# A change to a kernel

A Trainium2 kernel in Tile. Each change is traced through the code before it is run; then its result is given, and at the end why.

## The inputs

From the reference program:

~~~python
D_MODEL = 1024
BATCH = 1
SEQ = 1024
DEPTH = 1
N_META = 16
BLOCK = 128
WINDOW = 128
HEAD_DIM = 64
A_HEADS = D_MODEL // 256
A_V_DIM = 2 * HEAD_DIM
A_WIDTH = A_HEADS * A_V_DIM
B_HEADS = D_MODEL // 128
B_KV_HEADS = max(1, B_HEADS // 4)
B_GROUP = B_HEADS // B_KV_HEADS
B_WIDTH = B_HEADS * HEAD_DIM
D_FF = -(-8 * D_MODEL // (3 * 256)) * 256
EPS = 1e-6
QA_W = A_HEADS * 2 * HEAD_DIM
KA_W = A_HEADS * 2 * HEAD_DIM
VA_W = A_WIDTH
QB_W = B_WIDTH
KB_W = B_KV_HEADS * HEAD_DIM
VB_W = B_KV_HEADS * HEAD_DIM
GATE_W = D_MODEL
PROJ_W = QA_W + KA_W + VA_W + QB_W + KB_W + VB_W + 2 * GATE_W
kernel_name = "hybrid_diffattn_swa_gated_encoder"
_drawn_inputs = setup_inputs
def setup_inputs(seed: int = 0) -> dict:
    key = jax.random.key(seed)
    ks = jax.random.split(key, 20)
    def w(k, shape, fan_in):
        return jax.random.normal(k, shape, jnp.float32) * (fan_in ** -0.5)
    def gain(k, shape):
        return 1.0 + 0.02 * jax.random.normal(k, shape, jnp.float32)
    return {
        "x": jax.random.normal(ks[0], (BATCH, SEQ, D_MODEL), jnp.float32),
        "meta_tokens": jax.random.normal(ks[1], (N_META, D_MODEL), jnp.float32),
        "norm_mix": gain(ks[2], (DEPTH, D_MODEL)),
        "w_in": w(ks[3], (DEPTH, D_MODEL, PROJ_W), D_MODEL),
        "lambda_q1": 0.1 * jax.random.normal(ks[4], (DEPTH, HEAD_DIM), jnp.float32),
        "lambda_k1": 0.1 * jax.random.normal(ks[5], (DEPTH, HEAD_DIM), jnp.float32),
        "lambda_q2": 0.1 * jax.random.normal(ks[6], (DEPTH, HEAD_DIM), jnp.float32),
        "lambda_k2": 0.1 * jax.random.normal(ks[7], (DEPTH, HEAD_DIM), jnp.float32),
        "subln_gain": gain(ks[8], (DEPTH, A_V_DIM)),
        "sink_logits": 0.5 * jax.random.normal(ks[9], (DEPTH, B_HEADS), jnp.float32),
        "w_branch_a": w(ks[10], (DEPTH, A_WIDTH, D_MODEL), A_WIDTH),
        "w_branch_b": w(ks[11], (DEPTH, B_WIDTH, D_MODEL), B_WIDTH),
        "w_out": w(ks[12], (DEPTH, D_MODEL, D_MODEL), D_MODEL),
        "norm_ffn": gain(ks[13], (DEPTH, D_MODEL)),
        "w_ff_gate": w(ks[14], (DEPTH, D_MODEL, D_FF), D_MODEL),
        "w_ff_up": w(ks[15], (DEPTH, D_MODEL, D_FF), D_MODEL),
        "w_ff_down": w(ks[16], (DEPTH, D_FF, D_MODEL), D_FF),
        "norm_final": gain(ks[17], (D_MODEL,)),
    }
def setup_inputs(seed=0):
    import zlib
    import numpy as np
    out = dict(_drawn_inputs(seed))
    spreads = {}
    factors = {'norm_mix': 3.231,
     'lambda_k1': 3.904,
     'lambda_q2': 4.143,
     'subln_gain': 6.242,
     'sink_logits': 64.0,
     'norm_ffn': 3.974,
     'norm_final': 8.264}
    for name, (base, spread) in spreads.items():
        noise = np.random.default_rng([zlib.crc32(name.encode()), seed]).standard_normal(out[name].shape)
        drawn = base * np.exp(spread * noise) if base else spread * noise
        out[name] = __import__('jax').numpy.asarray(drawn.astype(out[name].dtype))
    for name, factor in factors.items():
        out[name] = (out[name] * factor).astype(out[name].dtype)
    return out
~~~

## The kernel

This version passes the check below. Parts that the changes do not touch are left out, as marked.

~~~python
from contextlib import ExitStack
from itertools import chain
import concourse.bass as bass
import concourse.tile as tile
from concourse import mybir
from concourse.masks import make_identity
from concourse._compat import with_exitstack
F32 = mybir.dt.float32
F32R = mybir.dt.float32r
BF16 = mybir.dt.bfloat16
I32 = mybir.dt.int32
AF = mybir.ActivationFunctionType
ALU = mybir.AluOpType
AX = mybir.AxisListType
PSUM = bass.MemoryType.PSUM
DRAM = bass.MemoryType.DRAM
P = 128
S = 1024
D = 1024
NM = 16
L = S + NM
DC = D // P
NT = S // P
HD = 64
AH = 4
BH = 8
BG = 2
FF = 2816
NF = FF // P
EPS = 1e-6
LAMBDA_INIT = 0.2
FAR = 1e32
SC = 5
N_WAIT = 3
PP2 = 2
COMBINE_POOL = (0, 1, 2, 3)
SLOTS = "sgsgsngsgsgstntnt"
SLOTS_LAST = "sgsgsngsgsstntnt"
S_BUFS = (2, 2)
AT_BUFS = 2
G_BUFS = 3
HOLD = 36
GT_BUFS = 4
WB_BUFS = 7
G_HEAD = 10
G_FIRST = 30
QK_BUFS = 3
W_BUFS = 2
X_BUFS = 2
T_LAG = 1
V_AT = 2
E_STEPS = 1
OP_BUFS = 8
RING_RAW = 5
PAD = 96
P_BUFS = 10
S_TMP = 2
C_BUFS = 16
STAGGER = 3
LAST_V = 6
NJ = NF // 2
SCHED = dict(schedule_with_timeline_sim=True)
C_QA, C_KA, C_VA, C_QB, C_KB, C_VB, C_GA, C_GB = 0, 512, 1024, 1536, 2048, 2176, 2304, 3328
@with_exitstack
def encoder_block(ctx: ExitStack, tc: tile.TileContext, x, meta, norm_mix, w_in, lq1, lk1, lq2, lk2,
# ... lines 66 to 71 left out
    def f32(ap):
        return ap.bitcast(F32)
    def pool(name, side="left", space=None, bufs=1):
        kw = {} if space is None else {"space": space}
        if space is not DRAM:
            kw["reuse_waits"] = "tile"
        cm = tc.tile_pool(name=name, bufs=bufs, side=side, **kw)
        p = cm.__enter__()
        return p, lambda: cm.__exit__(None, None, None)
# ... lines 81 to 83 left out
    def bank(p, tag, name, bufs):
        return p.tile([P, 512], F32, tag=tag, name=name, bufs=bufs)
    qa_d = [dram.tile([2, P, S], F32, name=f"qa_d{h}") for h in range(AH)]
    ka_d = [dram.tile([2, P, L], F32, name=f"ka_d{h}") for h in range(AH)]
    va_d = [dram.tile([P, 2, 9, P], F32, name=f"va_d{h}") for h in range(AH)]
    g_d = [dram.tile([P, S], F32, name=f"g_d{i}") for i in range(16)]
    ya_d = [dram.tile([P, S], F32, name=f"ya_d{h}") for h in range(4)]
    yb_d = [dram.tile([P, S], F32, name=f"yb_d{h}") for h in range(4)]
    ident = const.tile([P, P], F32, name="ident")
    make_identity(nc, ident)
    ones = const.tile([P, 1], F32, name="ones")
    nc.gpsimd.memset(ones, 1.0)
    neg_half = const.tile([P, 4], F32, name="neg_half")
    nc.gpsimd.memset(neg_half, -0.5)
    def split(hi, lo, src, lo_eng):
        nc.scalar.activation(hi, src, AF.Copy)
        lo_eng.tensor_tensor(lo, src, f32(hi), ALU.subtract)
    def rstd_of(ss, n, parts, name):
        r = small.tile([P, 1], F32, tag="rstd", name=name)
        nc.gpsimd.tensor_scalar(r[:parts], ss, 1.0 / n, EPS, ALU.mult, ALU.add)
        nc.gpsimd.tensor_tensor(r[:parts], r[:parts], neg_half[:parts, 0:1], ALU.pow)
        return r
    def row(p, src, n, name):
        t = p.tile([P, n], F32, name=name, bufs=1)
        nc.sync.dma_start(t, src.broadcast_to([P, n]))
        return t
    def normed(p, src, parts, gain, name, tag="xn", bufs=2, on_pool=False):
        xn = p.tile([P, D], F32, tag=tag, name=f"xn_{name}", bufs=bufs)
        ss = small.tile([P, 1], F32, tag="ss", name=f"ss_{name}")
        nc.scalar.activation(xn[:parts], src, AF.Square, accum_out=ss[:parts])
        r = rstd_of(ss[:parts], D, parts, f"rstd_{name}")
        if on_pool:
            nc.gpsimd.tensor_scalar(xn[:parts], src, r[:parts], 1.0, ALU.mult, ALU.mult)
            nc.gpsimd.tensor_tensor(xn[:parts], xn[:parts], gain[:parts], ALU.mult)
        else:
            nc.vector.scalar_tensor_tensor(xn[:parts], src, r[:parts], gain[:parts], ALU.mult, ALU.mult)
        return xn
    def transposed(pp, xn, parts, hi, lo, at, name):
        for b in range(2):
            pt = pp(f"ptn_{name}_{b}").rearrange("p (c t) -> p c t", c=4)
            for c in range(4):
                k = 4 * b + c
                nc.tensor.transpose(pt[:, c, :parts], xn[:parts, k * P:(k + 1) * P], ident[:parts, :parts])
            h = hi[:, 4 * b:4 * b + 4, at:at + parts]
            nc.scalar.activation(h, pt[:, :, :parts], AF.Copy)
            nc.vector.tensor_tensor(lo[:, 4 * b:4 * b + 4, at:at + parts], pt[:, :, :parts], f32(h), ALU.subtract)
    acon, close_acon = pool("acon", "right")
    hpool, close_hpool = pool("hpool", "right")
# ... lines 132 to 135 left out
    def pp_bank(name):
        return bank(psum1, "pp", name, 3 if psum1 is not psum2 else PP2)
    hT_hi = hpool.tile([P, DC, L], F32R, name="hT_hi")
    hT_lo = hpool.tile([P, DC, L], F32R, name="hT_lo")
    Q_CHUNKS = [(0, 512), (512, 512)]
    A_CHUNKS = [(0, 352), (352, 352), (704, 336)]
    KB_CHUNKS = [(0, 256), (256, 256), (512, 256), (768, 272)]
    QB_CHUNKS = [(0, 256), (256, 256), (512, 256), (768, 256)]
    K_CHUNKS = [(0, 384), (384, 384), (768, 272)]
    queue = []
    def prep(col, name, p=None, lo_eng=None):
        w = wpool.tile([P, DC, P], F32, tag="w", name=f"w_{name}", bufs=2)
        nc.sync.dma_start(w, w_in[:, col:col + P].rearrange("(c p) n -> p c n", p=P))
        p, bufs = (p, 1) if p else (wpool, W_BUFS)
        wh = p.tile([P, DC, P], F32R, tag="wh", name=f"wh_{name}", bufs=bufs)
        wl = p.tile([P, DC, P], F32R, tag="wl", name=f"wl_{name}", bufs=bufs)
        split(wh, wl, w, lo_eng or nc.gpsimd)
        return wh, wl
    order = [C_KB, C_QB, C_VB]
    for h in range(AH):
        order += [C_QA + h * P, C_VA + h * P, C_KA + h * P]
# ... lines 157 to 160 left out
    def ensure(n):
        while order and len(prepped) < n:
            col = order.pop(0)
            prepped[col] = prep(col, f"c{col}", lo_eng=nc.vector if col == C_QB else None)
    turning_v = []
    def project_steps(col, chunks, name, evac):
        wh, wl = prepped.pop(col)
        terms = [(wh, hT_hi), (wh, hT_lo), (wl, hT_hi)]
        for at, n in chunks:
            ps = pp_bank(f"pp_{name}_{at}")
            for c in range(DC):
                for i, (a, b) in enumerate(terms):
                    nc.tensor.matmul(ps[:, :n], a[:, c, :], b[:, c, at:at + n],
                                     start=(c == 0 and i == 0), stop=(c == DC - 1 and i == 2))
                if c == DC - 1:
                    evac(ps[:, :n], at, n)
                yield
    def project(col, chunks, name, evac):
        ensure(1)
        for i, _ in enumerate(project_steps(col, chunks, name, evac)):
            if i % DC == V_AT and turning_v:
                next(turning_v[0], None)
        ensure(W_BUFS - 1)
    def evac_split(scale, consume):
        def run(ps, at, n):
            st = stage.tile([P, 2, 512], F32R, tag="qk", name="qk_stage", bufs=QK_BUFS)
            hi, lo = st[:, 0, :n], st[:, 1, :n]
            if scale is None:
                nc.scalar.activation(hi, ps, AF.Copy)
                nc.vector.tensor_tensor(lo, ps, f32(hi), ALU.subtract)
            else:
                nc.scalar.activation(hi, ps, AF.Copy, scale=scale)
                nc.vector.scalar_tensor_tensor(lo, ps, scale, f32(hi), ALU.mult, ALU.subtract)
            consume(f32(st), at, n)
        return run
    def project_v(col, name, evac):
        vt = bpool.tile([P, L + NM], F32, tag="vt", name=f"vt_{name}", bufs=1)
        project(col, K_CHUNKS, name, lambda ps, at, n: nc.scalar.copy(vt[:, at:at + n], ps))
        nc.vector.tensor_copy(vt[:, L:L + NM], vt[:, S:L])
        def turn():
            for b in range(3):
                nb = 4 if b < 2 else 1
                kp = P if b < 2 else 2 * NM
                pt = pp_bank(f"pv_{name}_{b}").rearrange("p (c t) -> p c t", c=4)
                for i in range(nb):
                    k = 4 * b + i
                    nc.tensor.transpose(pt[:kp, i, :], vt[:, k * P:k * P + kp], ident)
                evac(pt[:kp, :nb, :], 4 * b, nb, kp)
                yield
        turning_v[:] = [turn()]
    def flush_v():
        for g in turning_v:
            for _ in g:
                pass
    bpool, close_bpool = pool("bpool")
    kb = [bpool.tile([P, 2, NT, 144], F32R, name=f"kb{g}") for g in range(BG)]
    vb = [bpool.tile([P, 9, P], F32R, name=f"vb{g}") for g in range(BG)]
    mds = [bpool.tile([P, 4, P], F32, name=f"bmd{i}") for i in range(2)]
    for i in range(2):
        nc.gpsimd.memset(f32(vb[i])[:, 8, :], 0.0)
        nc.gpsimd.memset(mds[i], 0.0)
    def kb_consume(st, at, n):
        b0, nb = at // P, n // P
        for g in range(BG):
            rows = slice(64 * g, 64 * g + 64)
            for hl in range(2):
                for var, dst in ((0, slice(64 * hl, 64 * hl + 64)), (1, slice(64 - 64 * hl, 128 - 64 * hl))):
                    nc.sync.dma_start(f32(kb[g])[dst, var, b0:b0 + nb, 0:P],
                                      st[rows, hl, :nb * P].rearrange("p (b k) -> p b k", k=P))
                    if n % P:
                        nc.sync.dma_start(f32(kb[g])[dst, var, :, P:144],
                                          st[rows, hl, nb * P:n].unsqueeze(1).broadcast_to([64, NT, NM]))
    def vb_evac(pt, k0, nb, kp):
        for g in range(BG):
            src = pt[:, :, 64 * g:64 * g + 64]
            hi = vb[g][:kp, k0:k0 + nb, 0:64]
            lo = vb[g][:kp, k0:k0 + nb, 64:128]
            nc.scalar.activation(hi, src, AF.Copy)
            nc.vector.tensor_tensor(lo, src, f32(hi), ALU.subtract)
    def new_qb(g):
        return bpool.tile([P, 4, S], F32R, tag="qb", name=f"qb{g}", bufs=1)
    def qb_steps(g, qb, jj):
        j = 2 * g + jj
        def consume(st, at, n):
            for par in range(2):
                for hl in range(2):
                    nc.sync.dma_start(f32(qb)[64 * hl:64 * hl + 64, 2 * jj + par, at:at + n],
                                      st[64 * par:64 * par + 64, hl, :n])
        return project_steps(C_QB + j * P, QB_CHUNKS if j < 2 else Q_CHUNKS, f"qb{j}", evac_split(qbs[:, j:j + 1], consume))
    def project_qb(g, qb):
        for jj in range(2):
            ensure(1)
            for _ in qb_steps(g, qb, jj):
                pass
            ensure(W_BUFS - 1)
    def attend_b(g, t, qb):
        nm = f"{g}_{t}"
        b0, b1 = max(t - 1, 0), min(t + 2, NT)
        nb = b1 - b0
        W = nb * 144
        j0 = b0 - t + 1
        tb = tbx[:, j0:j0 + nb, :].rearrange("p j k -> p (j k)")
        st = bpool.tile([P, 4, 432], F32, tag="bs", name=f"bs_{nm}", bufs=2)
        mn = small.tile([P, 4], F32, tag="bmn", name=f"bmn_{nm}")
        dn = small.tile([P, 4], F32, tag="bdn", name=f"bdn_{nm}")
        es = small.tile([P, 4], F32, tag="bes", name=f"bes_{nm}")
        hs = slice(4 * g, 4 * g + 4)
        for r in range(4):
            ps = bank(psum1, "bs", f"bps_{nm}_{r}", 2)
            for v in range(2):
                nc.tensor.matmul(ps[:, :W], qb[:, r, t * P:(t + 1) * P],
                                 kb[g][:, v, b0:b1, :].rearrange("p b k -> p (b k)"), start=(v == 0), stop=(v == 1))
            nc.vector.tensor_tensor_reduce(st[:, r, :W], ps[:, :W], tb, 2.0 ** -(4 * g + r + 1), nsink[:, 4 * g + r:4 * g + r + 1],
                                           ALU.add, ALU.min, mn[:, r:r + 1])
        nc.vector.tensor_tensor(es, mn, sinkb[:, hs], ALU.add)
        for r in range(4):
            nc.scalar.activation(st[:, r, :W], st[:, r, :W], AF.Exp, bias=mn[:, r:r + 1], scale=-1.0,
                                 accum_out=dn[:, r:r + 1])
        nc.scalar.activation(es, es, AF.Exp)
        nc.vector.tensor_tensor(dn, dn, es, ALU.add)
        nc.vector.reciprocal(dn, dn)
        for r in range(4):
            nc.gpsimd.tensor_scalar(st[:, r, :W], st[:, r, :W], dn[:, r:r + 1], 1.0, ALU.mult, ALU.mult)
        md = mds[t % 2]
        own = (t - b0) * 144 + P
        nc.gpsimd.tensor_copy(md[:, :, 0:2 * NM].rearrange("p r (a k) -> p r a k", a=2),
                              st[:, :, own:own + NM].unsqueeze(2).broadcast_to([P, 4, 2, NM]))
        def finish():
            py = bank(psum1, "by", f"bpy_{nm}", 1)
            blocks = [(k, P, (k - b0) * 144) for k in range(b0, b1)] + [(8, P, (t - b0) * 144 + P)]
            for k, kp, o in blocks:
                pt = bank(psum1, "bt", f"bpt_{nm}_{k}", 2).rearrange("p (r t) -> p r t", r=4)
                for r in range(4):
                    nc.tensor.transpose(pt[:kp, r, :], st[:, r, o:o + P] if k < 8 else md[:, r], ident)
                tr = bpool.tile([P, 2, 4, P], F32R, tag="btr", name=f"btr_{nm}_{k}", bufs=4)
                nc.scalar.activation(tr[:kp, 0], pt[:kp], AF.Copy)
                lo = tr[:, 1] if k < 8 else tr[:NM, 0]
                nc.vector.tensor_tensor(lo, pt[:lo.shape[0]], f32(tr[:lo.shape[0], 0]), ALU.subtract)
                for hl in range(2 if k < 8 else 1):
                    nc.tensor.matmul(py, vb[g][:kp, k, :], tr[:kp, hl].rearrange("p r t -> p (r t)"),
                                     start=(k == b0 and hl == 0), stop=(k == 8))
            y1 = bpool.tile([64, 512], F32, tag="by1", name=f"by1_{nm}", bufs=2)
            nc.scalar.copy(y1, py[64:128])
            nc.vector.tensor_tensor(y1, py[0:64], y1, ALU.add)
            for jj in range(2):
                for par in range(2):
                    r = 2 * jj + par
                    nc.sync.dma_start(yb_d[2 * g + jj][64 * par:64 * par + 64, t * P:(t + 1) * P],
                                      y1[:, r * P:(r + 1) * P])
        return finish
    qb = new_qb(0)
    qbs = acon.tile([P, 4], F32, name="qbs")
    for j in range(4):
        nc.gpsimd.memset(qbs[0:64, j:j + 1], -(2.0 ** (2 * j - 2)))
        nc.gpsimd.memset(qbs[64:128, j:j + 1], -(2.0 ** (2 * j - 1)))
    gmix = bpool.tile([P, D], F32, tag="bys", name="gmix", bufs=1)
    xts, xns, done, early = {}, {}, [], []
    def load_x(t):
        xts[t] = bpool.tile([P, D], F32, tag="btr", name=f"x_{t}", bufs=4)
        if t < NT:
            nc.sync.dma_start(xts[t], x[t * P:(t + 1) * P, :])
        else:
            nc.sync.dma_start(xts[t][:NM], meta)
    def norm_x(t):
        parts = P if t < NT else NM
        i = len(done)
        done.append(t)
        tag, bufs = ("vt", 1) if i % 3 == 2 else ("bs", 2)
        xns[t] = normed(bpool, xts.pop(t)[:parts], parts, gmix, f"a{t}", tag=tag, bufs=bufs)
    def turn_x(t):
        parts = P if t < NT else NM
        transposed(lambda name: bank(psum1, ("bt", "bs")[t % 2], name, 2), xns.pop(t), parts, hT_hi, hT_lo, t * P, f"a{t}")
    def advance(n):
        while n > 0 and early:
            g, left = early[0]
            next(g)
            n -= 1
            if left == 1:
                early.pop(0)
            else:
                early[0] = (g, left - 1)
    zeros = bpool.tile([P, 512], BF16, tag="by1", name="zeros", bufs=2)
    nc.vector.memset(zeros, 0.0)
    idle = bank(psum1, "by", "idle", 1)
    for _ in range(15):
        nc.tensor.matmul(idle, zeros[:, 0:P], zeros, start=True, stop=True)
    load_x(0)
    nc.sync.dma_start(gmix, norm_mix.broadcast_to([P, D]))
    load_x(1)
    ensure(2)
    w_q1 = bpool.tile([P, D], F32, tag="btr", name="w_q1", bufs=4).rearrange("p (c n) -> p c n", n=P)
# ... lines 352 to 357 left out
    zeros = bpool.tile([P, 512], BF16, tag="by1", name="zeros", bufs=2)
    nc.vector.tensor_scalar(zeros, xn0[:, 0:512], 0.0, None, ALU.mult)
    for _ in range(7):
        nc.tensor.matmul(idle, zeros[:, 0:P], zeros, start=True, stop=True)
    q1_h, q1_l = (bpool.tile([P, DC, P], F32R, tag=tag, name=f"{tag}_q1", bufs=1) for tag in ("wh", "wl"))
    split(q1_h, q1_l, w_q1, nc.vector)
# ... lines 364 to 399 left out
    dist = acon.tile([P, 1920], F32, name="dist")
    tbx = acon.tile([P, 3, 144], F32, name="tbx")
    for i in range(2):
        cols = slice(960 * i, 960 * i + 960)
        it = bpool.tile([P, 960], I32, tag="btr", name=f"it{i}", bufs=4)
        nc.gpsimd.iota(it, [[-1, 960]], base=896 - 960 * i, channel_multiplier=1)
        nc.vector.tensor_copy(dist[:, cols], it)
        neg = bpool.tile([P, 960], F32, tag="btr", name=f"neg{i}", bufs=4)
        nc.vector.tensor_scalar(neg, dist[:, cols], -1.0, None, ALU.mult)
        nc.vector.tensor_tensor(dist[:, cols], dist[:, cols], neg, ALU.max)
    far = bpool.tile([P, 384], F32, tag="btr", name="far", bufs=4)
    win = dist[:, 768:1152]
# ... lines 412 to 414 left out
    for j in range(3):
        nc.gpsimd.memset(tbx[:, j, P:144], 0.0 if j == 1 else FAR)
    no_dist = acon.tile([P, NM], F32, name="no_dist")
    nc.gpsimd.memset(no_dist, 0.0)
    far_a = acon.tile([P, 1], F32, name="far_a")
    nc.gpsimd.memset(far_a, 3e38)
    gsub = acon.tile([P, 1], F32, name="gsub")
    nc.sync.dma_start(gsub, subln.rearrange("o p -> p o"), allow_slow_non_contiguous=True)
    nc.vector.tensor_scalar(gsub, gsub, 1.0 - LAMBDA_INIT, None, ALU.mult)
    sinkb = acon.tile([P, BH], F32, name="sinkb")
    nc.sync.dma_start(sinkb, sink.broadcast_to([P, BH]))
    nsink = acon.tile([P, BH], F32, name="nsink")
    nc.vector.tensor_scalar(nsink, sinkb, -1.0, None, ALU.mult)
    neglam = acon.tile([P, 1], F32, name="neglam")
    lam_in = bpool.tile([P, 4, HD], F32, tag="by1", name="lam_in", bufs=2)
    for i, v in enumerate((lq1, lk1, lq2, lk2)):
        nc.sync.dma_start(lam_in[:, i, :], v.broadcast_to([P, HD]))
    lam_p = bpool.tile([P, 2, HD], F32, tag="bys", name="lam_p", bufs=1)
    nc.vector.tensor_tensor(lam_p, lam_in[:, 0::2, :], lam_in[:, 1::2, :], ALU.mult)
    lam_s = acon.tile([P, 2], F32, name="lam_s")
    nc.vector.tensor_reduce(lam_s, lam_p, AX.X, ALU.add)
    nc.scalar.activation(lam_s, lam_s, AF.Exp)
    nc.vector.tensor_scalar(neglam, lam_s[:, 1:2], lam_s[:, 0:1], LAMBDA_INIT, ALU.subtract, ALU.subtract)
    first_b = [attend_b(0, t, qb) for t in range(2)]
    project_v(C_VB, "vb", vb_evac)
    flush_v()
    def project_a(h):
        def q_consume(st, at, n):
            for m in range(2):
                nc.sync.dma_start(qa_d[h][m, :, at:at + n].rearrange("(a d) t -> d a t", a=2),
                                  st[64 * m:64 * m + 64, :, :n])
        def k_consume(st, at, n):
            for m in range(2):
                nc.sync.dma_start(ka_d[h][m, :, at:at + n].rearrange("(a d) t -> d a t", a=2),
                                  st[64 * m:64 * m + 64, :, :n])
        def va_evac(pt, k0, nb, kp):
            vs = stage.tile([P, 2, 4, P], F32R, tag="qk", name="va_stage", bufs=QK_BUFS)
            hi, lo = vs[:kp, 0, :nb, :], vs[:kp, 1, :nb, :]
            nc.scalar.activation(hi, pt, AF.Copy)
            nc.vector.tensor_tensor(lo, pt, f32(hi), ALU.subtract)
            nc.sync.dma_start(va_d[h][:kp, :, k0:k0 + nb, :], f32(vs)[:kp, :, :nb, :])
        project(C_QA + h * P, Q_CHUNKS, f"qa{h}", evac_split(-(2.0 ** (2 * h - 1)), q_consume))
        project_v(C_VA + h * P, f"va{h}", va_evac)
        project(C_KA + h * P, K_CHUNKS, f"ka{h}", evac_split(None, k_consume))
    def units_b(g, qb, pending=()):
        pending = list(pending)
        for t in range(len(pending), NT):
            if len(pending) > 1:
                pending.pop(0)()
            pending.append(attend_b(g, t, qb))
            if len(pending) > 1:
                pending.pop(0)()
        for p in pending:
            p()
# ... lines 469 to 479 left out
    def branch_w(p, o, src, nme, raw=None, low=None):
        w = (raw_tile(f"wbr{nme}_{o}")[:, 0:512] if raw is None else raw).rearrange("p (c n) -> p c n", n=P)
        nc.sync.dma_start(w, src[:, o * P:(o + 1) * P].rearrange("(c p) n -> p c n", p=P))
        wh = p.tile([P, 2, 4, P], F32R, tag="wh", name=f"wbh{nme}_{o}", bufs=WB_BUFS)
        split(wh[:, 0], wh[:, 1], w, low or nc.gpsimd)
        return wh
    def branch_mm(ps, w, src, tk):
        for j in range(4):
            for n, (a, b) in enumerate(((0, 0), (0, 1), (1, 0))):
                nc.tensor.matmul(ps, w[:, a, j, :], src(j, b, tk),
                                 start=(j == 0 and n == 0), stop=(j == 3 and n == 2))
    def gate_steps():
        for i in range(16):
            def g_evac(ps, at, n, i=i):
                st = gstage.tile([P, 512], F32, tag="g", name="gate_stage", bufs=G_BUFS)
                nc.scalar.copy(st, ps)
                nc.sync.dma_start(g_d[i][:, at:at + n], st)
            ensure(1)
            col = (C_GB if i < 8 else C_GA) + (i % 8) * P
            for _ in project_steps(col, Q_CHUNKS, f"g{i}", g_evac):
                yield
            ensure(W_BUFS - 1)
# ... lines 502 to 506 left out
    s0s = [apool.tile([P, 9 * P], F32, name=f"as0_{i}") for i in range(2)]
    for i in range(2):
        nc.gpsimd.memset(s0s[i][:, L + 2 * NM:], 0.0)
    def load_a(h):
        p = apool
        qs, ks = [None, None], [None, None]
        for m in (1, 0):
            q = qs[m] = p.tile([P, S], F32R, tag=f"q{m}", name=f"aq{h}_{m}")
            k = ks[m] = p.tile([P, 2, L], F32R, tag=f"k{m}", name=f"ak{h}_{m}")
            nc.sync.dma_start(f32(q), qa_d[h][m])
            nc.sync.dma_start(f32(k)[:, 0, :], ka_d[h][m])
            for hl in range(2):
                nc.sync.dma_start(f32(k)[64 - 64 * hl:128 - 64 * hl, 1, :], ka_d[h][m, 64 * hl:64 * hl + 64, :])
        v = p.tile([P, 2, 9, P], F32R, tag="v", name=f"av{h}")
        nc.gpsimd.memset(f32(v)[:, 0, 8, :], 0.0)
        nc.sync.dma_start(f32(v)[:, :, 0:8, :], va_d[h][:, :, 0:8, :])
        nc.sync.dma_start(f32(v)[:2 * NM, 0, 8, :], va_d[h][:2 * NM, 0, 8, :])
        nc.sync.dma_start(f32(v)[2 * NM:3 * NM, 0, 8, :], va_d[h][:NM, 1, 8, :])
        return qs, ks, v
    def scores_a(h, t, ld, s):
        slope = 2.0 ** -(2 * (h + 1))
        qs, ks, _ = ld
        nm = f"{h}_{t}"
        mn = small.tile([P, 2, 4], F32, tag="amn", name=f"amn_{nm}")
        dn = small.tile([P, 2], F32, tag="adn", name=f"adn_{nm}")
        u0 = 896 - t * P
        for m in (1, 0):
            s[m] = s0s[t % 2] if m == 0 else apool.tile([P, L], F32, tag="s1", name=f"as1_{nm}", bufs=S_BUFS[1])
            low = far_a
            for i, (k0, n) in enumerate(A_CHUNKS):
                ps = bank(psum2, "sc", f"aps_{nm}_{m}_{k0}", SC)
                for vv in range(2):
                    nc.tensor.matmul(ps[:, :n], qs[m][:, t * P:(t + 1) * P], ks[m][:, vv, k0:k0 + n],
                                     start=(vv == 0), stop=(vv == 1))
                parts = [(k0, min(k0 + n, S), dist[:, u0 + k0:u0 + min(k0 + n, S)])]
                if k0 + n > S:
                    parts.insert(0, (S, L, no_dist))
                for j, (a, b, far_by) in enumerate(parts):
                    nc.vector.tensor_tensor_reduce(s[m][:, a:b], ps[:, a - k0:b - k0], far_by, slope, low,
                                                   ALU.add, ALU.min, mn[:, m, i + j:i + j + 1])
                    low = mn[:, m, i + j:i + j + 1]
# ... lines 548 to 551 left out
            if m:
                (nc.gpsimd if t % 4 in COMBINE_POOL else nc.vector).tensor_scalar(
                    s[1][:, 0:L], s[1][:, 0:L], dn[:, 1:2], neglam, ALU.mult, ALU.mult)
            yield
        nc.vector.scalar_tensor_tensor(s[0][:, 0:L], s[0][:, 0:L], dn[:, 0:1], s[1][:, 0:L], ALU.mult, ALU.add)
        nc.gpsimd.tensor_copy(s[0][:, L:L + 2 * NM].rearrange("p (a k) -> p a k", a=2),
                              s[0][:, S:L].unsqueeze(1).broadcast_to([P, 2, NM]))
    def transpose_a(h, t, s, at_):
        i = t % 2
        for b in range(3):
            nb = 4 if b < 2 else 1
            kp = P
            pt = bank(psum2, "sc", f"apt_{h}_{t}_{b}", SC).rearrange("p (k t) -> p k t", k=4)
            for j in range(nb):
                k = 4 * b + j
                nc.tensor.transpose(pt[:kp, j, :], s[:, k * P:k * P + kp], ident)
            hi = at_[:kp, 4 * b:4 * b + nb, 0, i * P:(i + 1) * P]
            lo = at_[:, 4 * b:4 * b + nb, 1, i * P:(i + 1) * P] if b < 2 else hi[:NM]
            nc.scalar.activation(hi, pt[:kp, :nb], AF.Copy)
            nc.vector.tensor_tensor(lo, pt[:lo.shape[0], :nb], f32(hi)[:lo.shape[0]], ALU.subtract)
            yield
    def values_a(h, t, v, at_, py):
        cols = slice(t % 4 // 2 * 256, t % 4 // 2 * 256 + 256)
        for part in range(3):
            for k in range(3 * part, 3 * part + 3):
                kp = P
                for j, (a, b) in enumerate(((0, 0), (0, 1), (1, 0)) if k < 8 else ((0, 0),)):
                    nc.tensor.matmul(py[:, cols], v[:kp, a, k, :], at_[:kp, k, b, :],
                                     start=(k == 0 and j == 0), stop=(k == 8))
            yield
    def normed_a(h, c, py):
        nm = f"{h}_{c}"
        ysq = apool.tile([P, 512], F32, tag="ysq", name=f"ysq_{nm}", bufs=1)
        nc.scalar.activation(ysq, py, AF.Square)
        yg = apool.tile([P, 512], F32, tag="yg", name=f"yg_{nm}", bufs=2)
        nc.scalar.activation(yg, py, AF.Copy, scale=gsub)
        yield
        pst = bank(psum2, "sc", f"apst_{nm}", SC)
        for i in range(4):
            nc.tensor.matmul(pst[:, i:i + 1], ysq[:, i * P:(i + 1) * P], ones, start=True, stop=True)
        f = small.tile([P, 4], F32, tag="af", name=f"af_{nm}", bufs=2)
        nc.vector.tensor_scalar(f, pst[:, 0:4], 1.0 / P, EPS, ALU.mult, ALU.add)
        nc.gpsimd.tensor_tensor(f, f, neg_half, ALU.pow)
        for _ in range(N_WAIT):
            yield
        pf = bank(psum2, "sc", f"apf_{nm}", SC)
        for i in range(4):
            nc.tensor.transpose(pf[:, i * P:(i + 1) * P], f[:, i:i + 1].broadcast_to([P, P]), ident)
        nc.vector.tensor_tensor(yg, yg, pf, ALU.mult)
        nc.sync.dma_start(ya_d[h][:, c * 512:c * 512 + 512], yg)
# ... lines 602 to 604 left out
    def fill(n):
        while n > 0 and n_gates[0] > 0:
            n, n_gates[0] = n - 1, n_gates[0] - 1
            next(gates, None)
    acc = [None]
    def turn(done):
        h, t, s, at_, v = done
        yield from transpose_a(h, t, s[0], at_)
    def later(done):
        h, t, s, at_, v = done
        if t % 4 == 1:
            acc[0] = bank(psum2, "acc", f"apy_{h}_{t}", 1)
        yield from values_a(h, t, v, at_, acc[0])
        if t % 4 == 3:
            yield from normed_a(h, t // 4, acc[0])
    order_pe = tc.manual_schedule(engines={mybir.EngineType.PE})
    order_pe.__enter__()
    tiles, turning, tail = [], iter(()), []
    def step_tail():
        while tail and next(tail[0], True):
            tail.pop(0)
    for n in range(AH * NT + T_LAG):
        scoring, turning = iter(()), iter(())
        if n < AH * NT:
# ... lines 629 to 634 left out
            if t % 2 == 0:
                at_ = apool.tile([P, 9, 2, 256], F32R, tag="at", name=f"at{h}_{t}", bufs=AT_BUFS)
# ... lines 637 to 650 left out
        for _ in scoring:
            pass
        for _ in turning:
# ... lines 654 to 664 left out
    def half_op(p, name):
        return p.tile([P, 2, 4, 512], F32R, name=name)
    def block_pair(i, name, dtype):
        return bops.tile([P, 2, 4, 512], dtype, tag=f"x{i}", name=name, bufs=1)
# ... lines 669 to 675 left out
    def ps_bank(name):
        return bank(psum3, "bank", name, 4)
    n_gated = [0]
    def ps_bank_t(name):
        return bank(psum3, "bank_t", name, 4)
    pad, close_pad = pool("pad", "right")
    pad.tile([P, PAD // 4], F32, name="pad")
    ring, close_ring = pool("ring", "right")
    def op_tile(name):
        return ring.tile([P, 2, 512], F32R, tag="op", name=name, bufs=OP_BUFS)
    def raw_tile(name):
        return ring.tile([P, 1024], F32, tag="raw", name=name, bufs=RING_RAW)
    keep, close_keep = pool("keep", "right")
    a21, a22 = (keep.tile([P, 4, 512], F32, name=f"m_{n}") for n in ("21", "22"))
    m0, m1, ya0 = block_pair(0, "m0", F32), block_pair(1, "m1", F32), block_pair(2, "ya0", F32R)
    a11, asum, a12, w11 = m0[:, 0], m0[:, 1], m1[:, 0], m1[:, 1]
    def merged(o, half):
        return ((a11, a21), (a12, a22))[o // 4][half][:, o % 4]
    wopool, close_wo = pool("wopool", "right")
    w12, w21 = (wopool.tile([P, 4, 512], F32, name=f"w{n}") for n in ("12", "21"))
# ... lines 696 to 698 left out
    for j in range(4):
# ... lines 700 to 702 left out
        yb_t.append(ybpool.tile([P, 2, S], F32R, name=f"yb{j}"))
        if j % 2:
            for h in range(2):
                cols = slice(h * 512, h * 512 + 512)
                for k in (j - 1, j):
                    split(yb_t[k][:, 0, cols], yb_t[k][:, 1, cols], (a12, w11)[h][:, k], nc.vector)
    def yb(j, b, tk):
        return yb_t[j][:, b, tk]
    ya_t, raw_ya = {}, {}
    def load_ya(half):
        for i in range(2):
            raw_ya[half, i] = raw_tile(f"raw_ya{half}_{i}")
            for k in range(2):
                nc.sync.dma_start(raw_ya[half, i][:, k * 512:k * 512 + 512], ya_d[2 * i + k][:, half * 512:half * 512 + 512])
    def split_ya(half, j):
        hi, lo = (ya0[:, b, j] for b in range(2)) if half == 0 else (ya_t[j][:, b] for b in range(2))
        split(hi, lo, raw_ya[half, j // 2][:, j % 2 * 512:j % 2 * 512 + 512], nc.vector)
    def ya(j, b, tk):
        return ya_t[j][:, b] if tk.start else ya0[:, b, j]
# ... lines 722 to 724 left out
    def right_o(p, j):
        if p == 6:
            src = t2[j // 2][:, j % 2 * 512:j % 2 * 512 + 512]
        else:
            src = {1: w11, 2: w21, 5: w11, 3: obpools.get("w22"), 7: w12, 4: w21}[p][:, j]
        i = (1, 2, 6, 5, 3, 7, 4).index(p) % 2
        ob = rights[p, j] = obpools[i].tile([P, 2, 512], F32R, tag="ob_o", name=f"ob_o{p}_{j}", bufs=4)
        split(ob[:, 0], ob[:, 1], src, nc.vector)
    def left_o(p, j):
        oa = lefts[p, j] = op_tile(f"oa_o{p}_{j}")
        split(oa[:, 0], oa[:, 1], {1: a11, 2: a12, 6: asum, 5: a11, 3: a12}[p][:, j], nc.vector)
    def left_t(p, u):
        oa = lefts[p, u] = op_tile(f"oa_o{p}_{u}").rearrange("p a (c n) -> p a c n", n=P)
        split(oa[:, 0], oa[:, 1], {7: a21, 4: a22}[p][:, :, u * P:(u + 1) * P], nc.vector)
    obpools[0] = wopool
    def load_wo(w, row, col):
        nc.sync.dma_start(w, w_o[row * 512:row * 512 + 512, col * 512:col * 512 + 512].rearrange("(c p) n -> p c n", p=P))
    def gated(i, o, half, w, src):
        tk = slice(half * 512, half * 512 + 512)
        gt = ypool.tile([P, 512], F32, tag="gt", name=f"gt_{i}_{o}_{half}", bufs=GT_BUFS)
        nc.sync.dma_start(gt, g_d[8 * i + o][:, tk])
        nc.scalar.activation(gt, gt, AF.Sigmoid)
        n_gated[0] += 1
        ps = (ps_bank_t if n_gated[0] % 2 else ps_bank)(f"ppa_{o}_{half}_{i}")
        branch_mm(ps, w, src, tk)
        return gt, ps, tk
# ... lines 751 to 770 left out
    for j in range(4):
        ya_t[j] = yapool.tile([P, 2, 512], F32R, name=f"ya1_{j}")
# ... lines 773 to 775 left out
    for n, (o, half) in enumerate(order_a):
# ... lines 777 to 779 left out
        nc.vector.tensor_tensor(gt, gt, ps, ALU.mult)
        nc.gpsimd.tensor_tensor(merged(o, half), gt, merged(o, half), ALU.add)
        if 4 <= n < 8:
            right_o(2, n - 4)
# ... lines 784 to 799 left out
    def h2_tile(name):
        return h2pool.tile([P, D], F32, tag="h2", name=name, bufs=NT)
# ... lines 802 to 806 left out
    first_f = [late_pool.tile([P, 1024], F32, name=f"first_f{i}") for i in range(2)]
    h2_d = [dram.tile([P, D], F32, name=f"h2_d{t}") for t in range(NT)]
    def out_add(t, q, ps):
        cols = slice(q * 512, q * 512 + 512)
        nc.vector.tensor_tensor(h2[t][:, cols], h2[t][:, cols], ps, ALU.add)
    first, rest, order_pm = (1, 2), (6, 5, 7, 3, 4), (1, 2, 6, 5, 7, 3, 4)
    N_EARLY, N_KEPT = 4, 1
# ... lines 814 to 819 left out
    a_d = {p: [dram.tile([P, 512], F32, name=f"aop_{p}_{j}") for j in range(NJ)] for p in order_pm}
    ops, prepared, used, loaded, freed = {}, [0], [0], [0], [0]
    def prepare(limit=OP_BUFS):
        while prepared[0] < len(steps):
            kind, s = steps[prepared[0]]
            need = 1 if kind == "f" else 2
            if used[0] + need > limit or (kind == "d" and prepared[0] >= nf + loaded[0]):
                break
            used[0] += need
            ops[kind, s] = weights(s[2], s[0], s[1]) if kind == "f" else ops_pm(*s)
            prepared[0] += 1
        while prepared[0] >= nf and loaded[0] < min(len(steps) - nf, freed[0] + RING_RAW):
            load_d(*steps[nf + loaded[0]][1])
            loaded[0] += 1
    raws, temps, spools = {}, {}, []
    def load_unit(i, fp, ahead=None):
        src = (w_g, w_u)[i]
        if ahead is not None:
            w = ahead.rearrange("p (c n) -> p c n", n=P)
            nc.sync.dma_start(w, src[:, fp * 256:fp * 256 + P].rearrange("(c p) n -> p c n", p=P))
            raws[i, fp, 0], raws[i, fp, 1] = w[:, 0:4], w[:, 4:8]
            return
        for kh in range(2):
            w = raw_tile(f"wf{i}_{fp}_{kh}").rearrange("p (c n) -> p c n", n=256)
            nc.sync.dma_start(w, src[kh * 512:kh * 512 + 512, fp * 256:fp * 256 + 256].rearrange("(c p) n -> p c n", p=P))
            raws[i, fp, kh] = w
    def weights(i, fp, p):
        if (p == 1 and fp) or (p == 6 and fp < N_EARLY):
            load_unit(i, fp, raw_tile(f"wf{i}_{fp}") if p == 1 and fp < N_EARLY else None)
        nm = f"{i}_{fp}_{p}"
# ... lines 850 to 852 left out
        src = {1: a11, 2: a12, 6: a11, 7: a21, 3: a12, 4: a22}.get(p)
        if p == 6:
            s1 = temps[i, fp] = spools[0].tile([P, 4, P], F32, tag="s", name=f"s1_{nm}", bufs=S_TMP)
# ... lines 856 to 862 left out
        op = op_tile(f"wop_{nm}").rearrange("p a (c n) -> p a c n", n=P)
        split(op[:, 0], op[:, 1], src, nc.vector if (p in first and 0 < fp < N_EARLY) or (p == 6 and not fp) else nc.gpsimd)
        return op
    wt, late, raws_d = {}, [], {}
    def load_d(p, j):
        ra = raws_d[p, j] = raw_tile(f"ra_{p}_{j}")
        def block(row, col, out):
            r = (2 * j + row) * P
            nc.sync.dma_start(out, w_d[r:r + P, col * 512:col * 512 + 512])
        nc.sync.dma_start(ra[:, 0:512], a_d[p][j])
        if p == 1:
# ... lines 874 to 882 left out
    def ops_pm(p, j):
        nm = f"{p}_{j}"
# ... lines 885 to 887 left out
        def later(*steps):
            late.extend(steps)
# ... lines 890 to 903 left out
        oa, ob = op_tile(f"oa_{nm}"), op_tile(f"ob_{nm}")
        split(oa[:, 0], oa[:, 1], left, nc.gpsimd if p in (7, 3) or p == 4 and j < NJ - LAST_V else nc.vector)
        split(ob[:, 0], ob[:, 1], right, nc.vector)
        if p > 1:
# ... lines 908 to 911 left out
    def four(t):
        return t.rearrange("p (c t) -> p c t", c=4)
    xns, sums_t, held = {}, {}, {}
    def norm_f(t):
        xn = raw_tile(f"xn_f{t}")
        ss = small.tile([P, 1], F32, tag="ss", name=f"ss_f{t}")
        nc.scalar.activation(xn, h2[t], AF.Square, accum_out=ss)
        r = rstd_of(ss, D, P, f"rstd_f{t}")
        nc.vector.scalar_tensor_tensor(xn, h2[t], r, gffn, ALU.mult, ALU.mult)
        nc.sync.dma_start(h2_d[t], h2[t])
        xns[t] = xn
    def turn_f(t):
        xn = xns.pop(t)
        half, u = divmod(t, 4)
        cols = slice(u * P, u * P + P)
        pts = []
        kept = None if half else h2_tile(f"kept_{u}")
        for b in range(2):
            pt = four(ps_bank_t(f"ptn_f{t}_{b}"))
            for c in range(4):
                k = 4 * b + c
                nc.tensor.transpose(pt[:, c, :], xn[:, k * P:(k + 1) * P], ident)
            pts.append(pt)
            if b or not half:
                op = b22 if half else (b11, b21)[b]
                nc.scalar.activation(op[:, 0, :, cols], pt, AF.Copy)
                nc.vector.tensor_tensor(op[:, 1, :, cols], pt, f32(op[:, 0, :, cols]), ALU.subtract)
            if not half:
                nc.scalar.copy(four(kept[:, b * 512:b * 512 + 512]), pt)
        if not half:
            held[u] = kept
            return
        kept, more = held.pop(u), h2_tile(f"ts_{u}")
# ... lines 945 to 964 left out
    def product_o(p, j, u):
        oa, ob = lefts[p, j], rights[p, j]
        for k, (a, b) in enumerate(((0, 0), (0, 1), (1, 0))):
            nc.tensor.matmul(sets_o[p][u], oa[:, a, u * P:(u + 1) * P], ob[:, b, :],
                             start=(p in (1, 5) and j == 0 and k == 0),
                             stop=(p in (2, 3) and j == 3 and k == 2), skip_group_check=True)
    def product_t(p, u):
        oa = lefts[p, u]
        for j in range(4):
            for a, b in ((0, 0), (0, 1), (1, 0)):
                nc.tensor.matmul(set1[u], oa[:, a, j, :], rights[p, j][:, b, :], start=False,
                                 stop=(p == 4 and j == 3 and a == 1), skip_group_check=True)
    def ahead(n):
        if n + 8 < 20:
            p, j = steps_o[n + 8]
            right_o(p, j)
            left_o(p, j)
        else:
            right_o((7, 4)[n // 4 - 3], n % 4)
            left_t(*order_t[n - 12])
# ... lines 985 to 1007 left out
    TURN_O = {2: 0, 3: 1, 4: 2, 5: 3, 6: 4}
# ... lines 1009 to 1028 left out
    def p_tile(name):
        return pcopy.tile([P, 512], F32, tag="pc", name=name, bufs=P_BUFS)
    def c_tile(name):
        return cpools[0].tile([P, 512], F32, tag="c", name=name, bufs=C_BUFS) if cpools else p_tile(name)
    def split_t(u, ps_):
        cols = slice(u * P, u * P + P)
        for p in ps_:
            split(t_ops[p][:, 0, :, cols], t_ops[p][:, 1, :, cols], sums_t[u][p], nc.vector)
    st = {}
# ... lines 1038 to 1040 left out
        nm = f"{i}_{fp}"
# ... lines 1042 to 1053 left out
        def result(key, src, other=None):
            if i == 0:
                c = g[key] = (p_tile if key == "11" and fp < N_EARLY else c_tile)(f"c_{nm}_{key}")
                if other is not None:
                    nc.vector.tensor_tensor(c, src, other, ALU.add)
                    src = c
                nc.scalar.activation(c, src, AF.Silu)
            else:
                if other is not None:
                    nc.vector.tensor_tensor(other, src, other, ALU.add)
                    src = other
                nc.vector.tensor_tensor(g[key], g[key], src, ALU.mult)
# ... lines 1066 to 1095 left out
    TURN = {0: 5, 2: 6, 4: 7}
    SPLIT = {2: (0, (6, 5)), 3: (1, (6, 5)), 5: (2, (6, 5)), 7: (3, (6, 5))} | {8 + u: (u, (7, 4)) for u in range(4)}
# ... lines 1098 to 1115 left out
    y = ypool.tile([P, NT, D], F32, name="y")
    wtpool, close_wt = pool("wtpool")
    wt.update({n: wtpool.tile([P, NJ, 512], F32, name=f"wd_{n}") for n in "abcde"})
    upool, close_u = pool("upool")
    nfin = upool.tile([P, D], F32, name="nfin")
# ... lines 1121 to 1124 left out
    sums, sets = {}, {}
    BANKS = {1: 1, 6: 1, 7: 1, 4: 1, 2: 2, 5: 5, 3: 5}
    TARGET = {1: (0, 0), 2: (0, 0), 6: (0, 1), 3: (0, 1), 5: (1, 1), 7: (1, 1), 4: (1, 0)}
    LOADS = {2: (0, 0, 0), 6: (4, 0, 1), 5: (4, 1, 1), 3: (4, 1, 0)}
    def product_d(p, j, us_):
        oa, ob = ops["d", (p, j)]
        if BANKS[p] not in sets:
            sets[BANKS[p]] = [(ps_bank_t if BANKS[p] > 1 else ps_bank)(f"pd_{p}_{u}") for u in range(4)]
        ps = sets[BANKS[p]]
        for u in us_:
            for k, (a, b) in enumerate(((0, 0), (0, 1), (1, 0))):
                nc.tensor.matmul(ps[u], oa[:, a, u * P:(u + 1) * P], ob[:, b, :],
                                 start=(p in (1, 2, 5) and j == 0 and k == 0),
                                 stop=(p in (2, 3, 4) and j == NJ - 1 and k == 2), skip_group_check=True)
    def evict(p, u):
        half, col = TARGET[p]
        t, cols = 4 * half + u, slice(col * 512, col * 512 + 512)
# ... lines 1142 to 1144 left out
        if p in (2, 3, 7, 4):
            if t not in sums:
                sums[t] = upool.tile([P, 2], F32, name=f"ss_o{t}")
            sq = upool.tile([P, 512], F32, tag="sq", name=f"sq_{t}_{col}", bufs=2)
# ... lines 1149 to 1160 left out
        o = upool.tile([P, D], F32, tag="o", name=f"o_{t}", bufs=2)
        r = small.tile([P, 1], F32, tag="rstd", name=f"rstd_o{t}")
# ... lines 1163 to 1171 left out
    def finish_last(t, src):
        ss = sums[t]
        r = small.tile([P, 1], F32, tag="rstd", name=f"rstd_o{t}")
        nc.gpsimd.tensor_scalar(r, ss[:, 0:1], ss[:, 1:2], 1.0 / D, ALU.add, ALU.mult)
        nc.gpsimd.tensor_tensor(r, r, neg_half[:, 0:1], ALU.pow)
        yield
        o = upool.tile([P, D], F32, tag="o", name=f"o_{t}", bufs=2)
        nc.vector.scalar_tensor_tensor(o[:, 0:512], src, r, nfin[:, 0:512], ALU.mult, ALU.mult)
        nc.sync.dma_start(out[t * P:(t + 1) * P, 0:512], o[:, 0:512])
        nc.scalar.activation(o[:, 512:], y[:, t, 512:], AF.Copy, scale=r)
        nc.scalar.dma_start(out[t * P:(t + 1) * P, 512:], o[:, 512:])
    def advance_all():
        for g in list(running):
            if next(g, True):
                running.remove(g)
# ... lines 1187 to 1230 left out
_INS = ['x', 'meta_tokens', 'norm_mix', 'w_in', 'lambda_q1', 'lambda_k1', 'lambda_q2', 'lambda_k2',
        'subln_gain', 'sink_logits', 'w_branch_a', 'w_branch_b', 'w_out', 'norm_ffn', 'w_ff_gate',
        'w_ff_up', 'w_ff_down', 'norm_final']
_OUTS = [((1, 1024, 1024), 'float32')]
def kernel(**inputs):
# ... lines 1236 to 1242 left out
    for name in _INS:
        a = _np.ascontiguousarray(inputs[name])
        arrays[f"in_{name}_dram"] = a
        args.append(nc.dram_tensor(f"in_{name}_dram", a.shape, _mybir.dt.from_np(a.dtype), kind="ExternalInput").ap())
    for i, (shape, dtype) in enumerate(_OUTS):
        dt = _mybir.dt.from_np(_np.dtype(dtype))
        args.append(nc.dram_tensor(f"out_{i}_dram", shape, dt, kind="ExternalOutput").ap())
# ... lines 1250 to 1255 left out
~~~

## The check

Each version is built for the chip and then run in the instruction-level simulator with its race detector on. The run must end, and the outputs must be finite and agree with the reference within bounds. A version can fail by a data race, a semaphore race, a deadlock, NaN or inf, wrong values, a read of memory that it has not written, or a refusal by the build. The simulator fills memory that was never written with NaN and refuses most reads of bytes that still belong to an earlier tile. Tile gives a tile its slot at its first write; tiles of one tag take their slots in the order in which the code first writes them, while other ready work may be reordered; a deadlock over slots is found when the kernel is built. The race detector takes semaphore waits and drains, with what follows from them, as order. Queue order serves between TensorE's matmuls and transposes, except in the row-tile case below; on another engine it does not order a compute instruction's write after an earlier compute instruction's read, whatever the distance. It also counts as data races, when nothing orders them, two engines on one PSUM bank and 32-partition quadrant, reads included; two matmuls from different row tiles of one tiling mode into one bank and quadrant; and two Pool instructions in which different Q7 cores both read or both write the same 16 partitions, the cores being counted from each operand's start partition. A wait on an engine's compute instruction covers its earlier compute instructions. Most reads of SBUF or PSUM bytes last written under another tensor's name are refused, padding included.

## Change 1, to the kernel above

~~~diff
--- before.py
+++ after.py
@@ -193,14 +193,16 @@
                 nc.vector.scalar_tensor_tensor(lo, ps, scale, f32(hi), ALU.mult, ALU.subtract)
             consume(f32(st), at, n)
         return run
-    def project_v(col, name, evac):
-        vt = bpool.tile([P, L + NM], F32, tag="vt", name=f"vt_{name}", bufs=1)
+    def project_v(col, name, evac, copies=2):
+        vt = bpool.tile([P, S + P], F32, tag="vt", name=f"vt_{name}", bufs=1)
+        n_meta = copies * NM
         project(col, K_CHUNKS, name, lambda ps, at, n: nc.scalar.copy(vt[:, at:at + n], ps))
-        nc.vector.tensor_copy(vt[:, L:L + NM], vt[:, S:L])
+        nc.vector.tensor_copy(vt[:, L:S + n_meta].rearrange("p (a k) -> p a k", k=NM),
+                              vt[:, S:L].unsqueeze(1).broadcast_to([P, copies - 1, NM]))
         def turn():
             for b in range(3):
                 nb = 4 if b < 2 else 1
-                kp = P if b < 2 else 2 * NM
+                kp = P if b < 2 else n_meta
                 pt = pp_bank(f"pv_{name}_{b}").rearrange("p (c t) -> p c t", c=4)
                 for i in range(nb):
                     k = 4 * b + i
@@ -215,10 +217,7 @@
     bpool, close_bpool = pool("bpool")
     kb = [bpool.tile([P, 2, NT, 144], F32R, name=f"kb{g}") for g in range(BG)]
     vb = [bpool.tile([P, 9, P], F32R, name=f"vb{g}") for g in range(BG)]
-    mds = [bpool.tile([P, 4, P], F32, name=f"bmd{i}") for i in range(2)]
-    for i in range(2):
-        nc.gpsimd.memset(f32(vb[i])[:, 8, :], 0.0)
-        nc.gpsimd.memset(mds[i], 0.0)
+    mds = [bpool.tile([P, P], F32, name=f"bmd{i}") for i in range(2)]
     def kb_consume(st, at, n):
         b0, nb = at // P, n // P
         for g in range(BG):
@@ -283,22 +282,33 @@
             nc.gpsimd.tensor_scalar(st[:, r, :W], st[:, r, :W], dn[:, r:r + 1], 1.0, ALU.mult, ALU.mult)
         md = mds[t % 2]
         own = (t - b0) * 144 + P
-        nc.gpsimd.tensor_copy(md[:, :, 0:2 * NM].rearrange("p r (a k) -> p r a k", a=2),
+        nc.gpsimd.tensor_copy(md.rearrange("p (r a k) -> p r a k", r=4, a=2),
                               st[:, :, own:own + NM].unsqueeze(2).broadcast_to([P, 4, 2, NM]))
         def finish():
             py = bank(psum1, "by", f"bpy_{nm}", 1)
             blocks = [(k, P, (k - b0) * 144) for k in range(b0, b1)] + [(8, P, (t - b0) * 144 + P)]
             for k, kp, o in blocks:
                 pt = bank(psum1, "bt", f"bpt_{nm}_{k}", 2).rearrange("p (r t) -> p r t", r=4)
+                tr = bpool.tile([P, 2, 4, P], F32R, tag="btr", name=f"btr_{nm}_{k}", bufs=4)
+                if k == 8:
+                    nc.tensor.transpose(pt[:, 0, :], md, ident)
+                    tm = tr[:, 0, 0, :]
+                    nc.scalar.activation(tm, pt[:, 0, :], AF.Copy)
+                    for r in range(4):
+                        at = slice(32 * r, 32 * r + NM)
+                        nc.vector.tensor_tensor(tm[at], pt[at, 0, :], f32(tm[at]), ALU.subtract)
+                    for r in range(4):
+                        at = slice(32 * r, 32 * r + 32)
+                        nc.tensor.matmul(py[:, r * P:(r + 1) * P], vb[g][at, 8, :], tm[at], start=False, stop=(r == 3),
+                                         skip_group_check=True)
+                    continue
                 for r in range(4):
-                    nc.tensor.transpose(pt[:kp, r, :], st[:, r, o:o + P] if k < 8 else md[:, r], ident)
-                tr = bpool.tile([P, 2, 4, P], F32R, tag="btr", name=f"btr_{nm}_{k}", bufs=4)
-                nc.scalar.activation(tr[:kp, 0], pt[:kp], AF.Copy)
-                lo = tr[:, 1] if k < 8 else tr[:NM, 0]
-                nc.vector.tensor_tensor(lo, pt[:lo.shape[0]], f32(tr[:lo.shape[0], 0]), ALU.subtract)
-                for hl in range(2 if k < 8 else 1):
-                    nc.tensor.matmul(py, vb[g][:kp, k, :], tr[:kp, hl].rearrange("p r t -> p (r t)"),
-                                     start=(k == b0 and hl == 0), stop=(k == 8))
+                    nc.tensor.transpose(pt[:kp, r, :], st[:, r, o:o + P], ident)
+                nc.scalar.activation(tr[:, 0], pt, AF.Copy)
+                nc.vector.tensor_tensor(tr[:, 1], pt, f32(tr[:, 0]), ALU.subtract)
+                for hl in range(2):
+                    nc.tensor.matmul(py, vb[g][:, k, :], tr[:, hl].rearrange("p r t -> p (r t)"),
+                                     start=(k == b0 and hl == 0), stop=False, skip_group_check=True)
             y1 = bpool.tile([64, 512], F32, tag="by1", name=f"by1_{nm}", bufs=2)
             nc.scalar.copy(y1, py[64:128])
             nc.vector.tensor_tensor(y1, py[0:64], y1, ALU.add)
@@ -436,7 +446,7 @@
     nc.scalar.activation(lam_s, lam_s, AF.Exp)
     nc.vector.tensor_scalar(neglam, lam_s[:, 1:2], lam_s[:, 0:1], LAMBDA_INIT, ALU.subtract, ALU.subtract)
     first_b = [attend_b(0, t, qb) for t in range(2)]
-    project_v(C_VB, "vb", vb_evac)
+    project_v(C_VB, "vb", vb_evac, 8)
     flush_v()
     def project_a(h):
         def q_consume(st, at, n):
~~~

### Trace

1. The diff, hunk by hunk.
- Hunk 1: `project_v` gains `copies`; `vt` (tag "vt", bufs=1) widens from `L + NM` = 1056 to `S + P` = 1152 columns; the meta copy becomes a broadcast; the last transpose takes `kp = n_meta`.
- Hunk 2: `mds` shrinks from [P, 4, P] to [P, P]; the memsets of `vb[i][:, 8, :]` and `mds[i]` go.
- Hunk 3: the Pool copy fills `md` as (r, a, k); block 8 of `finish` becomes one transpose into `pt[:, 0, :]` (tag "bt"), a copy and four subtracts on `tm` (tag "btr"), and four 32-partition matmuls into `py` (tag "by"); blocks below 8 get `stop=False`.
- Hunk 4: the `C_VB` call passes `copies` = 8.

2. Is any column of `vt` read unwritten? `K_CHUNKS` writes 0:384, 384:768 and 768:1040. For `copies` = 8, `n_meta` = 128, so the copy writes `vt[:, 1040:1152]`, 112 columns = 7 × 16, from `vt[:, 1024:1040]` broadcast to [P, 7, 16]. Source and destination are disjoint. In `turn`, b = 0 and b = 1 read 0:512 and 512:1024; b = 2 reads `vt[:, 1024:1152]`, all written. For `copies` = 2 the copy writes 1040:1056 and b = 2 reads 1024:1056, so the unwritten tail 1056:1152 stays unread.

3. Space. `vt` grows 96 × 4 = 384 bytes per partition; the two `mds` fall from 2 × 2048 to 2 × 512, saving 3072. `bpool` shrinks by 2688 bytes.

4. The removed memset of `vb[i][:, 8, :]`: who writes those bytes now? With b = 2, `evac(pt[:kp, :nb, :], 4 * b, nb, kp)` has kp = 128, nb = 1, k0 = 8. `vb_evac` writes `vb[g][:128, 8:9, 0:64]` on ScalarE and `vb[g][:128, 8:9, 64:128]` on VectorE. That is the whole of block 8, and `flush_v()` traces it right after the `project_v` call. The first `finish` of `first_b` is called from lines left out (469 to 479); the printed lines call none before `flush_v()`. The waits that go with the memsets are the ones of `vb_evac` and of the first `md` copy on those Pool writes, and no other access leaned on them.

5. The removed memset of `mds`. The copy writes `md.rearrange("p (r a k) -> p r a k", r=4, a=2)`, 4 × 2 × 16 = 128 columns, the full tile, before `nc.tensor.transpose(pt[:, 0, :], md, ident)` reads it. On Pool it follows the four `tensor_scalar` writes of `st`; all operands start at partition 0 with 128 partitions, so each Q7 core keeps its own 16. Reuse: `first_b` fills `mds[0]` and `mds[1]`; at t = 2 `units_b` has two pending, so `pending.pop(0)()` traces finish 0 before `attend_b(g, 2, qb)` rewrites `mds[0]`; at t = 5 and t = 7 finish t − 2 was already popped in the earlier trip. Tile places the write-after-read wait on that tile.

6. Values of block 8. After the transpose, partition 32r + 16a + k of `pt[:, 0, :]` holds the weight of meta token k for head r. The copy puts the hi part in all of `tm`; the subtract at `slice(32 * r, 32 * r + NM)` turns a = 0 into the lo part, and a = 1 keeps hi. Partition p of `vb[g][:, 8, :]` holds meta token p mod 16. A contraction over 32 partitions gives (lo + hi) × V for head r into columns 128r:128r+128, matching the `(r t)` layout of `py`. The arithmetic agrees with the old form.

7. Operands of the subtracts. Start partitions are 0, 32, 64, 96, 16 partitions each; one input is in PSUM and one in SBUF, with the same start. No instruction has two SBUF inputs, so the quadrant hang cannot arise. The four touch disjoint partitions of `tm`, and each reads what ScalarE wrote, so each is ordered after the ScalarE read of the `pt` bank. Moving `tr = bpool.tile(...)` above the transposes alters nothing, since the slot is taken at the first write, still the activation.

8. Written-bits of `py`. For t = 0, blocks are k = 0, 1, 8; for t = 3, k = 2, 3, 4, 8; for t = 7, k = 6, 7, 8. The matmul at `k == b0 and hl == 0` has `start=True` and writes 128 partitions × 512 columns, so all bits are set in all four quadrants. The later ones, the four new ones included, accumulate. On the chip `stop` changes nothing here: the Trainium skill ("PSUM — Partial Sum Buffer") says the last-matmul flag has no observable effect on hardware.

9. Row tiles of the four new matmuls. `nc.tensor.matmul(py[:, r * P:(r + 1) * P], vb[g][at, 8, :], tm[at], ...)` with `at = slice(32 * r, 32 * r + 32)`. The Trainium skill ("TensorE: Matmul & The Clock Gate") says the row of the tile position comes from the start partition of the operands, and that matmuls in distinct row groups run concurrently.
- r = 0: rows 0:32, output columns 0:128, bytes 0:512 of the bank.
- r = 1: rows 32:64, columns 128:256, bytes 512:1024.
- r = 2: rows 64:96, columns 256:384.
- r = 3: rows 96:128, columns 384:512, bytes 1536:2048.
All four have K = 32, M = 128, so one tiling mode and four row tiles. `py` is `bank(psum1, "by", ..., 1)`, [P, 512] fp32 = 2048 bytes, one bank, and each output spans all four quadrants.

10. Does anything order these four against each other? Each waits for its own slice of `tm` from VectorE and for `vb`. None reads what another writes, and their columns are disjoint. A wait on the subtract for r = 1 says nothing about completion of the matmul for r = 0, because no subtract depends on a matmul of this block: all four are traced before the first. No drain and no wait on TensorE stands between them in the printed loop, which leaves queue order. The check states that queue order does not serve across row tiles and counts two matmuls from different row tiles of one mode into one bank and quadrant as a data race. The PSUM page cited in step 8 adds that such writes collide on the chip and that software has to synchronise them; a different address in the bank does not help. The pair r = 0, r = 1 is such a case at g = 0, t = 0, and again in each of the 16 calls of `finish`.

11. Remaining places. `nc.scalar.copy(y1, py[64:128])` and the add read `py` after all writes through Tile's dependency on the tile. The `va` path keeps `kp` = 32. Slot use of "bt" and "btr" per block is one each, in the same write order, so no new slot cycle forms. Whether the builder checks the start partition 96 or the group flags is not printed, and the verdict does not rest on it.

12. Weighing. Unwritten reads, space, values and slots closed in steps 2 to 8 and 11. The one open fault is that of step 10: four row tiles writing the single bank `py` with queue order only, which holds on every schedule from the first `finish`. The forecast is a data race, a PSUM bank conflict between row tiles, ahead of any comparison of outputs.

Verdict before the run: it fails with a data race (chance of passing: 10 in 100).

### Result

The version failed with a data race.

~~~text
PsumBankConflict: PSUM bank conflict (core 0): PE WRITE(bpy_0_0_1031) and the earlier PE WRITE(bpy_0_0_1031) both use PSUM bank 0, partitions 0-31, and nothing orders them: the earlier instruction is PE instruction #535 and engine PE is only synchronized with PE instructions through #525. PSUM collision: two Tensor Engine matmuls from different row tiles (stationary operands at SBUF partitions 0 and 32, tiling mode 32x128) write the same PSUM bank quadrant (partitions 0-127 and 0-127) without ordering. The PE array runs different row tiles of one tiling mode concurrently; on trn2 this is NRT error 1004 (PSUM_COLLISION) at 4 or more fp32 columns per matmul and silently wrong sums at 1-2 columns.
Prior Instruction I-1060 :  PE Matmult wait:S[DVE_49]>=83 out=[dt.float32@bpy_0_0_1031_set:[[512, 128], [1, 128]]] in=[dt.float32r@btr_0_0_8_1053_set:[[1024, 32], [1, 128]], dt.float32r@vb0_130_set+1024:[[1152, 32], [1, 128]]] start_tensor_calc=False stop_tensor_calc=False tile_size=(32, 128) tile_position=(0, 0) 
Current Instruction I-1061 :  PE Matmult wait:S[DVE_49]>=84 out=[dt.float32@bpy_0_0_1031_set+128:[[512, 128], [1, 128]]] in=[dt.float32r@btr_0_0_8_1053_set+32768:[[1024, 32], [1, 128]], dt.float32r@vb0_130_set+37888:[[1152, 32], [1, 128]]] start_tensor_calc=False stop_tensor_calc=False tile_size=(32, 128) tile_position=(32, 0) 
~~~

## Trying a fix

Step 10 found this fault. Both writes are to `bpy_0_0_1031`: I-1060 (PE #535) and I-1061 are its r = 0 and r = 1, at `tile_position` (0, 0) and (32, 0). PE is synchronized only through #525. The repair needs one row tile for all heads.

~~~diff
--- before.py
+++ after.py
@@ -219,4 +219,6 @@
     vb = [bpool.tile([P, 9, P], F32R, name=f"vb{g}") for g in range(BG)]
     mds = [bpool.tile([P, P], F32, name=f"bmd{i}") for i in range(2)]
+    mdiag = bpool.tile([P, 4, P], F32R, name="bmdiag")
+    nc.gpsimd.memset(f32(mdiag), 0.0)
     def kb_consume(st, at, n):
         b0, nb = at // P, n // P
@@ -290,17 +292,15 @@
             for k, kp, o in blocks:
                 pt = bank(psum1, "bt", f"bpt_{nm}_{k}", 2).rearrange("p (r t) -> p r t", r=4)
-                tr = bpool.tile([P, 2, 4, P], F32R, tag="btr", name=f"btr_{nm}_{k}", bufs=4)
                 if k == 8:
                     nc.tensor.transpose(pt[:, 0, :], md, ident)
-                    tm = tr[:, 0, 0, :]
-                    nc.scalar.activation(tm, pt[:, 0, :], AF.Copy)
+                    for r in range(4):
+                        at = slice(32 * r, 32 * r + 32)
+                        nc.scalar.activation(mdiag[at, r, :], pt[at, 0, :], AF.Copy)
                     for r in range(4):
                         at = slice(32 * r, 32 * r + NM)
-                        nc.vector.tensor_tensor(tm[at], pt[at, 0, :], f32(tm[at]), ALU.subtract)
-                    for r in range(4):
-                        at = slice(32 * r, 32 * r + 32)
-                        nc.tensor.matmul(py[:, r * P:(r + 1) * P], vb[g][at, 8, :], tm[at], start=False, stop=(r == 3),
-                                         skip_group_check=True)
+                        nc.vector.tensor_tensor(mdiag[at, r, :], pt[at, 0, :], f32(mdiag[at, r, :]), ALU.subtract)
+                    nc.tensor.matmul(py, vb[g][:, 8, :], mdiag.rearrange("p r t -> p (r t)"), start=False, stop=True)
                     continue
+                tr = bpool.tile([P, 2, 4, P], F32R, tag="btr", name=f"btr_{nm}_{k}", bufs=4)
                 for r in range(4):
                     nc.tensor.transpose(pt[:kp, r, :], st[:, r, o:o + P], ident)
@@ -309,5 +309,5 @@
                 for hl in range(2):
                     nc.tensor.matmul(py, vb[g][:, k, :], tr[:, hl].rearrange("p r t -> p (r t)"),
-                                     start=(k == b0 and hl == 0), stop=False, skip_group_check=True)
+                                     start=(k == b0 and hl == 0), stop=False)
             y1 = bpool.tile([64, 512], F32, tag="by1", name=f"by1_{nm}", bufs=2)
             nc.scalar.copy(y1, py[64:128])
~~~

One 128-row matmul replaces the four row tiles, so queue order serves among all writes of `py`. Off-diagonal blocks of `mdiag` stay zero, so each head still takes only its own 32 rows. The tile costs 2048 of the 2688 bytes saved in `bpool`. Reuse of the single `mdiag` across 16 finishes waits on the earlier matmul and needs no slot. What remains is a fault hidden behind the first message. Chance of passing: 87 in 100.

The patched version passed the check.

The run bears out that the unordered row tiles in `py` were the fault: the patch removes all four, the printed pair included, and the check then met no other fault. The patched version was not run on a chip. One row tile for all heads was one repair and not the only one: a wait between the matmuls, or a separate bank for each row tile, would also meet the rule. The patch cures the fault and keeps the single transpose and packed `md`. It gives up the four row tiles and, for block 8, the four slots of tag `btr`: successive calls of `finish` now share one `mdiag`. The forecast's 16 finishes rest on left-out calls of `units_b`, a guess.

## Why change 1 failed

The deciding rule stands in the message and in the Trainium skill ("PSUM — Partial Sum Buffer"): different row tiles of one tiling mode may not write one bank and quadrant unordered, disjoint columns included. Before the change, block 8 contracted over all 128 partitions, with zeros from the memsets of `vb` and `mds` as padding, so its matmuls formed no separate row tiles. A chip can meet the fault too: at 128 fp32 columns per matmul, the message gives error 1004 where the writes overlap in time.

The trace in hindsight. Step 10 decided it, on the tile count of step 9. Step 4 rested on left-out lines for where the first `finish` is called; so did the reuse of `mds` in step 5, which takes `first_b` to be the pending list, and the 16 calls of step 10, since no call of `units_b` is printed. Step 4 also left out, among the accesses that leaned on the memsets, the old transposes and matmuls of block 8, which read those zeros; nothing turned on it.

The result settles the doubt of step 11: the failing version was built with start partition 96 and its group flags, since the program ran. The values of step 6 were not compared there. The patched version passed with the same `md` copy and transpose and the same lo and hi rows, now in `mdiag`, which supports the layout but does not test the four short matmuls.

To carry over. When a change slices matmul operands into row tiles, that is, partition strips at different start partitions, check which PSUM bank and quadrants each output lands in. Different row tiles of one tiling mode that write the same bank and quadrant need a wait or an explicit drain between them, because queue order and disjoint columns do not protect them. Otherwise give them separate banks or quadrants, or make one row tile of them, for instance by a zero-padded 128-partition contraction.
